# A change to a kernel

A Trainium2 kernel in raw Bass. Each change is traced through the code before it is run; then its result is given, and at the end why.

## The inputs

From the reference program:

~~~python
D_MODEL = 1024
BATCH = 1
SEQ = 2048
DEPTH = 1
CTX_LEN = 256
GRID_W = 64
D_INNER = 2 * D_MODEL
ATTN_WIDTH = D_INNER // 2
SSD_WIDTH = D_INNER - ATTN_WIDTH
HEAD_DIM = 64
N_Q_HEADS = ATTN_WIDTH // HEAD_DIM
N_KV_HEADS = 4
Q_PER_KV = N_Q_HEADS // N_KV_HEADS
KV_WIDTH = N_KV_HEADS * HEAD_DIM
SSD_HEAD_DIM = 64
SSD_HEADS = SSD_WIDTH // SSD_HEAD_DIM
SSD_GROUPS = 2
SSD_HEADS_PER_GROUP = SSD_HEADS // SSD_GROUPS
D_STATE = 128
GN = SSD_GROUPS * D_STATE
D_CONV = 5
CHUNK = 128
Q_BLOCK = 128
ROPE_THETA = 10000.0
ATTN_SCALE = HEAD_DIM ** -0.5
EPS = 1e-6
CONV_CH = SSD_WIDTH + 2 * GN
OFF_V = KV_WIDTH
OFF_XBC = 2 * KV_WIDTH
OFF_DT = OFF_XBC + CONV_CH
CTX_COLS = OFF_DT + 2 * SSD_HEADS
PROJ_COLS = CTX_COLS + 2 * ATTN_WIDTH + SSD_WIDTH
kernel_name = "hymba_ssd_gqa_axial_dit_layer"
_drawn_inputs = setup_inputs
def setup_inputs(seed: int = 0) -> dict:
    key = jax.random.key(seed)
    ks = jax.random.split(key, 20)
    f32 = jnp.float32
    nrm = lambda k, shape, s: jax.random.normal(k, shape, f32) * s
    dt0 = jnp.exp(jax.random.uniform(ks[9], (DEPTH, 2, SSD_HEADS), f32, math.log(1e-3), math.log(1e-1)))
    return {
        "x": nrm(ks[0], (BATCH, SEQ, D_MODEL), 1.0),
        "c": nrm(ks[1], (BATCH, D_MODEL), 1.0),
        "ctx": nrm(ks[2], (BATCH, CTX_LEN, D_MODEL), 1.0),
        "c_ctx": nrm(ks[3], (D_MODEL,), 1.0),
        "ada_w": nrm(ks[4], (DEPTH, D_MODEL, 3 * D_MODEL), 0.5 * D_MODEL ** -0.5),
        "ada_b": nrm(ks[5], (DEPTH, 3 * D_MODEL), 0.01),
        "norm_g": 1.0 + nrm(ks[6], (DEPTH, D_MODEL), 0.05),
        "w_in": nrm(ks[7], (DEPTH, D_MODEL, PROJ_COLS), D_MODEL ** -0.5),
        "conv_w": nrm(ks[8], (DEPTH, D_CONV, CONV_CH), D_CONV ** -0.5),
        "conv_b": nrm(ks[10], (DEPTH, CONV_CH), 0.01),
        "dt_bias": dt0 + jnp.log(-jnp.expm1(-dt0)),
        "a_log": jnp.log(jax.random.uniform(ks[11], (DEPTH, 2, SSD_HEADS), f32, 1.0, 16.0)),
        "d_skip": 1.0 + nrm(ks[12], (DEPTH, SSD_HEADS), 0.05),
        "q_norm_g": 1.0 + nrm(ks[13], (DEPTH, HEAD_DIM), 0.05),
        "k_norm_g": 1.0 + nrm(ks[14], (DEPTH, HEAD_DIM), 0.05),
        "ssd_norm_g": 1.0 + nrm(ks[15], (DEPTH, SSD_WIDTH), 0.05),
        "w_out": nrm(ks[16], (DEPTH, D_INNER, D_MODEL), D_INNER ** -0.5),
        "final_g": 1.0 + nrm(ks[17], (D_MODEL,), 0.05),
    }
def setup_inputs(seed=0):
    import zlib
    import numpy as np
    out = dict(_drawn_inputs(seed))
    spreads = {}
    factors = {'ctx': 8.0,
     'c_ctx': 8.0,
     'ada_b': 6.786,
     'norm_g': 3.672,
     'conv_b': 51.895,
     'd_skip': 64.0,
     'q_norm_g': 8.0,
     'k_norm_g': 8.0,
     'ssd_norm_g': 16.912}
    for name, (base, spread) in spreads.items():
        noise = np.random.default_rng([zlib.crc32(name.encode()), seed]).standard_normal(out[name].shape)
        drawn = base * np.exp(spread * noise) if base else spread * noise
        out[name] = __import__('jax').numpy.asarray(drawn.astype(out[name].dtype))
    for name, factor in factors.items():
        out[name] = (out[name] * factor).astype(out[name].dtype)
    return out
~~~

## The kernel

This version passes the check below. Parts that the changes do not touch are left out, as marked.

~~~python
from contextlib import ExitStack
import numpy as np
import concourse.bass as bass
from concourse import mybir
P = 128
D_MODEL = 1024
SEQ = 2048
CTX = 256
TOK = CTX + SEQ
GRID_W = 64
HEAD_DIM = 64
N_Q = 16
N_KV = 4
Q_PER_KV = N_Q // N_KV
# ... lines 15 to 23 left out
LAT_TILES = SEQ // P
TILES = TOK // P
# ... lines 26 to 38 left out
AX = mybir.AxisListType
# ... lines 40 to 43 left out
def bcast(ap, dims):
    return bass.AP(tensor=ap.tensor, offset=ap.offset, ap=[list(ap.ap[0])] + [list(d) for d in dims])
def stage_modulation(nc, sem, io, keep):
    with ExitStack() as ctx:
        def sb(name, shape, dt=F32):
            return ctx.enter_context(nc.sbuf_tensor(name, shape, dt))
        SLOTS, CW = 3, 512
        CHUNKS = 3 * D_MODEL // CW
        rows = sb("rows", [P, P])
# ... lines 53 to 64 left out
        block = ctx.enter_context(nc.Block())
# ... lines 66 to 100 left out
        def _(act):
            act.wait_ge(cols_ready, 1)
            act.activation(silu_c[:].rearrange("p j k -> p (j k)"), keep["cols"][:, 0:2 * KD],
                           ACT.Silu).then_inc(c_ready, 1)
# ... lines 105 to 116 left out
                dve.tensor_copy(keep["shift"][:, j], mod[:, 0:KD, j]).then_inc(vecs_ready, 1)
# ... lines 118 to 120 left out
def split(dve, w_raw, w_hi, w_lo, hi_done, count, lo_done):
    dve.tensor_copy(w_hi, w_raw).then_inc(hi_done, 1)
    dve.wait_ge(hi_done, count)
    dve.tensor_tensor(w_lo, w_raw, w_hi.bitcast(F32), ALU.subtract).then_inc(lo_done, 1)
def stage_hidden(nc, sem, io, keep, h_hi, h_lo):
    with ExitStack() as ctx:
        def sb(name, shape, dt=F32):
            return ctx.enter_context(nc.sbuf_tensor(name, shape, dt))
# ... lines 129 to 134 left out
        ps_x = [ctx.enter_context(nc.psum_tensor(f"ps_x{b}", [P, 512], F32)) for b in range(4)]
# ... lines 136 to 142 left out
        block = ctx.enter_context(nc.Block())
        @block.sync
        def _(sync):
            for g, (tiles, tok, which) in enumerate(groups):
                if g >= 2:
                    sync.wait_ge(x_turned, KD * (g - 1))
                src = x_ctx if g == 0 else x_lat[:, g - 1]
                sync.dma_start(xin[:, g % 2, 0:tiles], src).then_inc(x_landed[g % 2], 16)
# ... lines 151 to 212 left out
        self.src, self.count, self.tiles, self.n_tiles = src, count, tiles, len(tiles)
        def sb(name, shape, dt=F32):
            return ctx.enter_context(nc.sbuf_tensor(f"{tag}_{name}", shape, dt))
# ... lines 216 to 231 left out
    def split(self, dve, b, slot):
        dve.wait_ge(self.w_landed, (b + 1) * 16)
        dve.wait_ge(self.w_used, b + 1)
        split(dve, self.w_raw[:], self.w_hi[:, slot], self.w_lo[:, slot], self.w_hi_done, b + 1, self.w_split)
    def products(self, pe, h_hi, h_lo, b, slot, i):
        n, bank = b * self.n_tiles + i, self.acc[i % 4][:, 0:COLS_W]
# ... lines 238 to 252 left out
        stored = [sem(f"{tag}stored{s}") for s in range(RING)]
        block = ctx.enter_context(nc.Block())
# ... lines 255 to 258 left out
            def body(b, slot):
                if count > 1:
                    tm.load(sync, b + 1)
                for i in range(nt):
                    sync.wait_ge(tm.acc_free, b * nt + i + 5)
                    sync.dma_start(dst(b, i), out[:, i % RING]).then_inc(stored[i % RING], 16)
# ... lines 265 to 268 left out
        def _(pe):
            def body(b, slot):
                for i in range(nt):
                    tm.products(pe, h_hi, h_lo, b, slot, i)
                tm.used(pe)
            tm.blocks(pe, body)
        @block.scalar
        def _(act):
            act.sem_inc(tm.acc_free, 4)
            def body(b, slot):
                for i in range(nt):
                    n, s = b * nt + i, i % RING
                    act.wait_ge(tm.acc_done, n + 1)
                    act.wait_ge(stored[s], 16 * (b * (nt // RING) + i // RING))
                    act.activation(out[:, s], tm.acc[i % 4][:, 0:COLS_W], func).then_inc(tm.acc_free, 1)
            tm.blocks(act, body)
        @block.vector
        def _(dve):
            dve.sem_inc(tm.w_used, RING)
            tm.split(dve, 0, 0)
            if count > 1:
                tm.blocks(dve, lambda b, slot: tm.split(dve, b + 1, 1 - slot))
def stage_heads(nc, sem, io, keep, h_hi, h_lo, tag, src, count, tiles, gain, gain_scale, dst):
    with ExitStack() as ctx:
        def sb(name, shape, dt=F32):
            return ctx.enter_context(nc.sbuf_tensor(f"{tag}_{name}", shape, dt))
        tm = TokenMajor(nc, sem, ctx, tag, src, count, tiles)
        turn = [ctx.enter_context(nc.psum_tensor(f"{tag}_turn{b}", [P, 512], F32)) for b in range(RING)]
# ... lines 297 to 313 left out
        block = ctx.enter_context(nc.Block())
# ... lines 315 to 348 left out
            def body(b, slot):
                for i in range(nt):
                    tm.products(pe, h_hi, h_lo, b, slot, i)
                    if i >= 2:
                        turn_tile(b, i - 2)
                tm.used(pe)
                turn_tile(b, nt - 2)
                turn_tile(b, nt - 1)
# ... lines 357 to 377 left out
            def body(b, slot):
                for i in range(nt + 3):
                    if i < nt:
                        take(b, i)
                    if 1 <= i <= nt:
                        rms(b, i - 1)
                    if i >= 3:
                        hi(b, i - 3)
# ... lines 386 to 460 left out
        last = pe.matmul(bank, w_lo[:, k], h_hi[:, k, tok:tok + width], start=False, stop=(k == KD - 1))
# ... lines 462 to 464 left out
        def sb(name, shape, dt=F32):
            return ctx.enter_context(nc.sbuf_tensor("cm_" + name, shape, dt))
# ... lines 467 to 477 left out
        stored = [sem(f"cm_stored{s}") for s in range(RING)]
# ... lines 479 to 481 left out
        block = ctx.enter_context(nc.Block())
# ... lines 483 to 487 left out
        def _(sync):
            def load(src, m):
                sync.wait_ge(w_split, m)
                sync.dma_start(w_raw[:], src).then_inc(w_landed, 16)
            loop(sync, XBC_TILES, lambda m, s: load(w_xbc[:, m], m))
            loop(sync, GATE_TILES, lambda m, s: load(w_gate[:, m], m + XBC_TILES))
# ... lines 494 to 574 left out
        def sb(name, shape, dt=F32):
            return ctx.enter_context(nc.sbuf_tensor("dt_" + name, shape, dt))
        w_raw, w_hi, w_lo = sb("w_raw", [P, KD, P]), sb("w_hi", [P, KD, P], F32R), sb("w_lo", [P, KD, P], F32R)
        head = sb("head", [NH, 4])
        raw, soft = sb("raw", [NH, TOK]), sb("soft", [NH, TOK])
        sums = sb("sums", [NH, 2, TOK])
        ones = sb("ones", [NH, P])
        cols = sb("cols", [P, 5, TILES, NH])
        total = cols[:, 3]
# ... lines 584 to 592 left out
        block = ctx.enter_context(nc.Block())
# ... lines 594 to 679 left out
    def __init__(self, cols):
        self.dt, self.cs, self.e_cs, self.e_total, self.weight = [cols[:, a] for a in range(5)]
def spread(x, at, d, g=None):
    heads = SSD_HEADS if g is None else HEADS_PER_GROUP
# ... lines 684 to 692 left out
        def sb(name, shape, dt=F32):
            return ctx.enter_context(nc.sbuf_tensor("sb_" + name, shape, dt))
        xbc = sb("xbc", [P, 2, XBC_TILES, P])
        rows = sb("rows", [P, 2, WIDTH + GROUPS * D_STATE])
# ... lines 697 to 704 left out
        (cols_landed, turned, rows_done, xw_done, state_sum, off_done, yb_done, decay_done, state_done) = [
            sem("sb_" + x) for x in names]
        landed = [sem(f"sb_landed{s}") for s in range(2)]
        stored = [sem(f"sb_stored{s}") for s in range(2)]
        yb_stored = [sem(f"sb_yb_stored{s}") for s in range(2)]
        src = dram["xbc"].rearrange("m p (c t) -> c p m t", t=P)
        ROWS = WIDTH + GROUPS * D_STATE
        block = ctx.enter_context(nc.Block())
        def steps(eng, body):
            for n in range(CTX_TILES):
                body(n, CTX_TILES - 1 - n, n % 2, False)
            with eng.Fori(0, LAT_TILES - 1, 2) as i:
                for u in range(2):
                    body(CTX_TILES + i + u, i * -1 + (TILES - 1 - u), u, True)
        @block.sync
        def _(sync):
            sync.dma_start(cols[:].rearrange("p a c h -> p (a c h)"), dram["dtcols"]).then_inc(cols_landed, 16)
            def body(n, c, s, latent):
                if latent:
                    sync.wait_ge(state_sum, n - 1)
                sync.dma_start(xbc[:, s], src[c]).then_inc(landed[s], 16)
            steps(sync, body)
# ... lines 727 to 795 left out
def stage_ssd_forward(nc, sem, io, keep, dram, cols):
# ... lines 797 to 800 left out
    with ExitStack() as ctx:
        def sb(name, shape, dt=F32):
            return ctx.enter_context(nc.sbuf_tensor("sf_" + name, shape, dt))
        bc = sb("bc", [P, 2, 2 * GROUPS, P])
        rows = sb("rows", [P, 2, WIDTH + GROUPS * D_STATE])
# ... lines 806 to 832 left out
        block = ctx.enter_context(nc.Block())
# ... lines 834 to 893 left out
        def _(pe):
            def add_state(n, s):
                pe.wait_ge(S["xw_done"], n + 1)
                pe.wait_ge(S["state_done"], n)
                for g in range(GROUPS):
                    last = pe.matmul(ps_state[:, g * GW:(g + 1) * GW],
# ... lines 900 to 902 left out
            def first(c, s):
                pe.wait_ge(diag_landed[s], 24 * (c - s) + 48)
                pe.wait_ge(S["cb_masked"], 2 * c)
                for g in range(GROUPS):
                    last = pe.matmul(ps_cb[:, g * P:(g + 1) * P], bc[:, s, g], bc[:, s, GROUPS + g], start=True,
                                     stop=True)
                last.then_inc(S["cb_done"], 1)
            def second(c, s):
                pe.wait_ge(S["state_done"], c + CTX_TILES)
                pe.wait_ge(S["y_a"], 2 * c)
                for g in range(GROUPS):
                    last = pe.matmul(ps_off[:, g * GW:(g + 1) * GW], bc[:, s, GROUPS + g],
# ... lines 915 to 919 left out
                for g in range(GROUPS):
                    for h in range(HEADS_PER_GROUP - 1, -1, -1):
                        head = g * HEADS_PER_GROUP + h
                        lo = (head - (h > 0)) * HEAD_DIM
                        last = pe.matmul(ps_y[:, lo:(head + 1) * HEAD_DIM], w[:, s, head],
# ... lines 925 to 927 left out
                for part in range(2):
                    pe.wait_ge(S["lo_done"], 2 * c + part)
                    for m in range(4):
                        at = (4 * part + m) * P
                        last = pe.transpose(ps_turn[:, m * P:(m + 1) * P], y[:, at:at + P], keep["ident"][:])
# ... lines 933 to 935 left out
        def _(act):
            def first(c, s):
# ... lines 938 to 946 left out
            def second(c, s):
                act.wait_ge(S["y_gated"], c + 1)
                act.wait_ge(S["squared"], c)
                act.activation(junk[:], y[:], ACT.Square,
                               accum_out=keep["ss_y"][:, bass.ds(c, 1)]).then_inc(S["squared"], 1)
# ... lines 952 to 964 left out
        def _(dve):
# ... lines 966 to 978 left out
            def decay(n, chunk):
                dve.wait_ge(S["state_done"], n)
                dve.tensor_tensor(by_head(decayed[:]), by_head(state[:]), spread(f.e_total, chunk, 0),
                                  ALU.mult).then_inc(S["decay_done"], 1)
# ... lines 983 to 988 left out
            def first(c, s):
                dve.wait_ge(S["cb_done"], c + 1)
                dve.wait_ge(S["w_done"], c)
                for d in range(2):
                    dve.tensor_tensor(cb[:, d], ps_cb[:, 0:GROUPS * P].rearrange("p (g t) -> p g t", t=P),
                                      bcast(masks[:, d], [(0, GROUPS), (1, P)]), ALU.mult).then_inc(S["cb_masked"], 1)
# ... lines 995 to 998 left out
                for h in range(SSD_HEADS):
                    dve.wait_ge(S["w_b"], SSD_HEADS * c + h + 1)
                    dve.scalar_tensor_tensor(w[:, s, h], cb[:, 0, h // HEADS_PER_GROUP],
                                             f.dt[:, c + CTX_TILES, h:h + 1], w[:, s, h], ALU.mult,
                                             ALU.add).then_inc(S["w_sum"], 1)
                dve.wait_ge(S["w_exp"], c + 1)
                dve.wait_ge(S["w_sum"], SSD_HEADS * (c + 1))
                dve.tensor_tensor(w[:, s], w[:, s], sums_f[:, s], ALU.mult).then_inc(S["w_done"], 1)
            def second(c, s):
# ... lines 1008 to 1013 left out
                dve.wait_ge(S["turned"], 2 * c)
                for g in range(GROUPS):
                    cut = slice(g * GW, (g + 1) * GW)
                    dve.tensor_tensor(by_head(y[:, cut]), by_head(ps_off[:, cut]), spread(f.e_cs, chunk, 0, g),
                                      ALU.mult).then_inc(S["y_a"], 1)
                advance(n, chunk)
                dve.wait_ge(S["y_diag"], c + 1)
                dve.wait_ge(S["y_a"], 2 * c + 2)
                dve.tensor_tensor(y[:], y[:], ps_y[:], ALU.add).then_inc(S["y_b"], 1)
                dve.wait_ge(S["skip_done"], c + 1)
                dve.wait_ge(S["y_b"], c + 1)
                dve.tensor_tensor(y[:], y[:], skip_x[:], ALU.add).then_inc(S["y_c"], 1)
                dve.wait_ge(S["y_c"], c + 1)
                dve.tensor_tensor(y[:], y[:], z[:, s], ALU.mult).then_inc(S["y_gated"], 1)
                for part in range(2):
                    dve.wait_ge(S["hi_done"], 2 * c + part + 1)
                    dve.wait_ge(S["stored_lo"], 16 * c)
                    cut = slice(part * 512, (part + 1) * 512)
                    dve.tensor_tensor(t_lo[:, cut], ps_turn[:], t_hi[:, cut].bitcast(F32),
# ... lines 1033 to 1274 stand in the diff
    with ExitStack() as ctx:
        def sb(name, shape, dt=F32):
            return ctx.enter_context(nc.sbuf_tensor("ou_" + name, shape, dt))
        w_raw = sb("w_raw", [P, 2, D_MODEL])
        w_hi, w_lo = sb("w_hi", [P, K2, D_MODEL], F32R), sb("w_lo", [P, K2, D_MODEL], F32R)
        gate, final = sb("gate", [P, D_MODEL]), sb("final", [P, D_MODEL])
        yt = sb("yt", [P, 2, 2, K2, P], F32R)
        x, junk = sb("x", [P, 2, D_MODEL]), sb("junk", [P, D_MODEL])
        part, part2 = sb("part", [P, D_MODEL]), sb("part2", [P, D_MODEL])
        rms_y, rstd_y = sb("rms_y", [P, LAT_TILES]), sb("rstd_y", [P, LAT_TILES])
        ss, rms, rstd = sb("ss", [P, 1]), sb("rms", [P, 1]), sb("rstd", [P, 1])
        ps = [[ctx.enter_context(nc.psum_tensor(f"ou_ps{s}{h}", [P, 2 * HALF], F32)) for h in range(2)]
              for s in range(2)]
        names = ("consts", "w_scaled", "w_hi_done", "w_split", "y_rms", "y_rstd", "attn_done", "ssd_done", "part_done",
                 "mixed", "added", "squared", "rms_done", "rstd_done", "normed")
        (consts, w_scaled, w_hi_done, w_split, y_rms, y_rstd, attn_done, ssd_done, part_done, mixed, added, squared,
# ... lines 1291 to 1293 left out
        stored = [sem(f"ou_stored{s}") for s in range(2)]
# ... lines 1295 to 1298 left out
        block = ctx.enter_context(nc.Block())
        def tiles(eng, body):
            with eng.Fori(0, LAT_TILES - 1, 2) as i:
# ... lines 1302 to 1304 left out
        def _(sync):
            sync.dma_start(gate[:], keep["gate_dram"].unsqueeze(0).broadcast_to([P, D_MODEL])).then_inc(consts, 16)
            sync.dma_start(final[:], io["final_g"].unsqueeze(0).broadcast_to([P, D_MODEL])).then_inc(consts, 16)
            for k in range(K2):
                if k >= 2:
                    sync.wait_ge(w_split, k - 1)
                sync.dma_start(w_raw[:, k % 2], w_src[k]).then_inc(w_landed[k % 2], 16)
        @block.gpsimd
        def _(pool):
            def load(n, s):
                pool.wait_ge(ssd_done, n + 1)
                pool.wait_ge(stored[s], 8 * (n - s))
                for half, src in enumerate(srcs):
                    for a in range(2):
                        pool.dma_start(yt[:, s, a, half * KD:(half + 1) * KD].bitcast(F32), src[n, a]).then_inc(
# ... lines 1320 to 1323 left out
        def _(pe):
            pe.sem_inc(ssd_done, 2)
            def body(n, s):
                pe.wait_ge(landed[s], 40 * (n - s) + 80)
                pe.wait_ge(mixed, n + 1)
                for half in range(2):
                    for k in range(half * KD, (half + 1) * KD):
                        pe.wait_ge(w_split, k + 1)
                        for a, w in ((0, w_hi), (0, w_lo), (1, w_hi)):
                            for c in range(2):
                                last = pe.matmul(ps[s][half][:, c * HALF:(c + 1) * HALF], yt[:, s, a, k],
# ... lines 1335 to 1360 left out
        def _(dve):
# ... lines 1362 to 1364 left out
            for k in range(K2):
# ... lines 1366 to 1369 left out
                else:
                    row = ROW_SSDG + k - KD
# ... lines 1372 to 1392 left out
def build(nc, io, out):
    with ExitStack() as ctx:
        made = []
        def sem(name):
            made.append(nc.alloc_semaphore(name=name))
            return made[-1]
# ... lines 1399 to 1402 left out
        def sb(name, shape, dt=F32):
            return ctx.enter_context(nc.sbuf_tensor(name, shape, dt))
        def scratch(name, shape):
            return nc.dram_tensor(name, shape, F32).ap()
        NH = 2 * SSD_HEADS
        dram = {
            "xbc": scratch("xbc_t", [XBC_TILES, P, TOK]), "gate": scratch("gate_t", [WIDTH // P, P, SEQ]),
            "z": scratch("z_rows", [LAT_TILES, P, WIDTH]), "v": scratch("v_rows", [TILES, P, N_KV * HEAD_DIM]),
            "k": scratch("k_t", [2, N_KV, HEAD_DIM, TOK]), "q": scratch("q_t", [2, N_Q, HEAD_DIM, SEQ]),
            "cs": scratch("cs_rows", [NH, TOK]), "dtcols": scratch("dt_factors", [P, 5 * TILES * NH]),
            "x": scratch("x_rows", [TILES, P, WIDTH]), "b": scratch("b_rows", [TILES, P, GROUPS * D_STATE]),
# ... lines 1414 to 1416 left out
        keep = {"ident": sb("ident", [P, P]), "cols": sb("cols", [P, P]), "shift": sb("shift", [P, 2, KD]),
                "scale": sb("scale", [P, 2, KD]), "eps": sb("eps", [P, 1]), "one": sb("one", [P, 1]),
                "pick": sb("pick", [P, 2, P]), "ss_y": sb("ss_y", [P, LAT_TILES]),
                "gate_dram": scratch("gate_vec", [D_MODEL])}
        stage_modulation(nc, sem, io, keep)
        with ExitStack() as hs:
            h_hi = hs.enter_context(nc.sbuf_tensor("h_hi", [P, KD, TOK], F32R))
# ... lines 1424 to 1452 left out
    ident = np.eye(P, dtype=np.float32)
# ... lines 1454 to 1487 left out
~~~

## The check

Each version is built for the chip and then run in the instruction-level simulator with its race detector on. The run must end, and the outputs must be finite and agree with the reference within bounds. A version can fail by a data race, a semaphore race, a deadlock, NaN or inf, wrong values, a read of memory that it has not written, or a refusal by the build. The simulator fills memory that was never written with NaN and refuses most reads of bytes that still belong to an earlier tile.

## Change 1, to the kernel above

~~~diff
--- before.py
+++ after.py
@@ -1033,242 +1033,325 @@
                                       ALU.subtract).then_inc(S["lo_done"], 1)
             steps(dve, context, first, second)
 def stage_attention(nc, sem, io, keep, dram):
-    N_G, ODD = N_KV, HEAD_DIM
+    HEADS_Q = Q_PER_KV * P
+    GROUPS_ALL = LAT_TILES * N_KV
     CHUNKS = [(0, 1024), (1024, 1024), (2048, TOK - 2048)]
-    UNITS = [(0, 4), (4, 4), (8, 4), (12, 4), (16, 2)]
-    ON_ACT = (0, 2, 4)
-    PAIRS = TILES // 2
+    N_CH = Q_PER_KV * len(CHUNKS)
+    POOL_TILES = 12
+    SHIFT_ROW, ODD = HEAD_DIM, HEAD_DIM
+    FOLD_AT, SHIFT_AT = 1, 13
     with ExitStack() as ctx:
         def sb(name, shape, dt=F32):
             return ctx.enter_context(nc.sbuf_tensor("at_" + name, shape, dt))
-        k_hi, k_lo = sb("k_hi", [P, N_KV, TOK], F32R), sb("k_lo", [P, N_KV, TOK], F32R)
+        k_hi = sb("k_hi", [P, N_KV, TOK], F32R)
+        k_lo = sb("k_lo", [P, N_KV, TOK], F32R)
         v = sb("v", [P, TILES, N_KV * HEAD_DIM])
-        q = sb("q", [P, 2, Q_PER_KV, P], F32R)
+        q = sb("q", [P, N_KV, Q_PER_KV, P], F32R)
+        q_shift = sb("q_shift", [P, N_KV, Q_PER_KV, P], F32R)
         gate = sb("gate", [P, 2, 2, P])
-        prob = sb("prob", [P, 2, TOK])
-        prob_t = sb("prob_t", [P, 2, TILES, Q_PER_KV * P])
-        top, neg_top = sb("top", [P, 2, 3]), sb("neg_top", [P, 2])
-        sums = sb("sums", [P, 2, Q_PER_KV, 3])
-        total, recip = sb("total", [P, 2, Q_PER_KV]), sb("recip", [P, 2, Q_PER_KV])
-        diag = sb("diag", [P, Q_PER_KV, P])
-        halves = sb("halves", [P, Q_PER_KV * P])
-        fold, ones = sb("fold", [P, HEAD_DIM]), sb("ones", [P, HEAD_DIM])
-        gated, o32 = sb("gated", [P, 2 * P]), sb("o32", [P, 2 * P])
+        prob = sb("prob", [P, 2, TILES, HEADS_Q])
+        top, neg_top = sb("top", [P, Q_PER_KV, len(CHUNKS)]), sb("neg_top", [P, Q_PER_KV])
+        diag = sb("diag", [P, Q_PER_KV, P], F32R)
+        sum_pool, sum_dve = sb("sum_pool", [P, 2 * HEADS_Q]), sb("sum_dve", [P, 2 * HEADS_Q])
+        sum_all = sb("sum_all", [P, HEADS_Q])
+        folded_pool, halves = sb("folded_pool", [P, HEADS_Q]), sb("halves", [P, HEADS_Q])
+        fold, ones, ones_r = sb("fold", [P, HEAD_DIM]), sb("ones", [P, P]), sb("ones_r", [P, P], F32R)
+        from_fold = sb("from_fold", [P, HEADS_Q])
+        gated, recip = sb("gated", [P, 2 * P]), sb("recip", [P, 2 * P])
         o_hi, o_lo = sb("o_hi", [P, 2, 2 * P], F32R), sb("o_lo", [P, 2, 2 * P], F32R)
-        scores = ctx.enter_context(nc.psum_tensor("at_scores", [P, 5 * 512], F32))
-        turn = [ctx.enter_context(nc.psum_tensor(f"at_turn{b}", [P, 512], F32)) for b in range(2)]
-        ps_o = ctx.enter_context(nc.psum_tensor("at_ps_o", [P, 512], F32))
-        names = ("kv_landed", "consts", "scored", "chunk_top", "top_done", "exp_done", "turned", "act_read",
-                 "dve_read", "pv_done", "halves_done", "total_done", "recip_done", "diag_done", "folded",
-                 "gated_done", "o32_done", "hi_done", "lo_done", "q_used")
-        (kv_landed, consts, scored, chunk_top, top_done, exp_done, turned, act_read, dve_read, pv_done, halves_done,
-         total_done, recip_done, diag_done, folded, gated_done, o32_done, hi_done, lo_done, q_used) = [
-             sem("at_" + x) for x in names]
-        q_landed = [sem(f"at_q_landed{s}") for s in range(2)]
+        ps_max = ctx.enter_context(nc.psum_tensor("at_ps_max", [P, 2 * 1024], F32))
+        ps_s = ctx.enter_context(nc.psum_tensor("at_ps_s", [P, 2 * HEADS_Q], F32))
+        ps_o = ctx.enter_context(nc.psum_tensor("at_ps_o", [P, HEADS_Q], F32))
+        ps_x = ctx.enter_context(nc.psum_tensor("at_ps_x", [P, HEADS_Q], F32))
+        names = ("kv_landed", "blank", "row_of_ones", "consts", "max_scored", "chunk_top", "top_done", "diag_done", "spread_done",
+                 "shift_done", "scored", "exp_done", "pv_done", "halves_done", "pool_added", "pool_sum", "dve_added",
+                 "sum_done", "folded", "read_fold", "recip_done", "gated_done", "o32_done", "hi_done", "lo_done")
+        (kv_landed, blank, row_of_ones, consts, max_scored, chunk_top, top_done, diag_done, spread_done, shift_done, scored,
+         exp_done, pv_done, halves_done, pool_added, pool_sum, dve_added, sum_done, folded,
+         read_fold, recip_done, gated_done, o32_done, hi_done, lo_done) = [sem("at_" + x) for x in names]
+        q_landed = [sem(f"at_q_landed{s}") for s in range(N_KV)]
         gate_landed = [sem(f"at_gate_landed{s}") for s in range(2)]
         stored = [sem(f"at_stored{s}") for s in range(2)]
-        q_src = dram["q"].rearrange("s (g r) d (n t) -> n g s d r t", r=Q_PER_KV, t=P)
+        q_src = dram["q"].rearrange("s (g r) d (n t) -> s n g d r t", r=Q_PER_KV, t=P)
         gate_src = dram["gate"].rearrange("(g j) p (n t) -> n g p j t", j=2, t=P)
         o_dst = dram["ya"].rearrange("s (g j) p (n t) -> s n g p j t", j=2, t=P)
         block = ctx.enter_context(nc.Block())
         class Step:
-            def __init__(self, n, g, r):
-                self.n, self.g, self.r, self.group, self.head = n, g, r, n * N_G + g, (n * N_G + g) * Q_PER_KV + r
+            def __init__(self, n, g, counter=None):
+                self.n, self.g, self.m, self.counter = n, g, n * N_KV + g, counter
                 known = isinstance(n, int)
-                heads = LAT_TILES * N_Q
-                self.scores = not known or self.head < heads
-                self.turn = not known or 1 <= self.head <= heads
-                self.pv = not known or 1 <= self.group <= heads // Q_PER_KV
-                self.fold = r == 0 and (not known or 2 <= self.group <= heads // Q_PER_KV + 1)
-                self.s = r % 2
-                self.gs = g % 2
+                self.maxima = not known or self.m + 2 < GROUPS_ALL
+                self.shift = not known or -1 <= self.m and self.m + 1 < GROUPS_ALL
+                self.scores = not known or 0 <= self.m < GROUPS_ALL
+                self.pv = not known or 1 <= self.m <= GROUPS_ALL
+                self.fold = not known or 2 <= self.m <= GROUPS_ALL + 1
+                self.s = g % 2
+            def at(self, d):
+                return self.n + (self.g + d) // N_KV, (self.g + d) % N_KV
+            def of(self, x, d):
+                ahead, g = divmod(self.g + d, N_KV)
+                return x[self.n + ahead, g] if self.counter is None else x[1 + ahead:][self.counter, g]
+            def later(self, m):
+                return not isinstance(self.n, int) or self.m >= m
         def steps(eng, body):
-            def tile(n):
-                for g in range(N_G):
-                    for r in range(Q_PER_KV):
-                        body(Step(n, g, r))
-            tile(0)
-            with eng.Fori(1, LAT_TILES) as n:
-                tile(n)
-            for g in range(2):
-                for r in range(Q_PER_KV if g == 0 else 1):
-                    body(Step(LAT_TILES, g, r))
+            for g in range(-2, N_KV):
+                body(Step(0, g))
+            with eng.Fori(0, LAT_TILES - 2) as before:
+                for g in range(N_KV):
+                    body(Step(before + 1, g, before))
+            for g in range(N_KV + 2):
+                body(Step(LAT_TILES - 1, g))
         @block.sync
         def _(sync):
-            for half in range(2):
-                rows = slice(half * HEAD_DIM, (half + 1) * HEAD_DIM)
-                for part, dst in ((0, k_hi), (1, k_lo)):
-                    sync.dma_start(dst[rows].bitcast(F32), dram["k"][part].rearrange("g d t -> d g t")).then_inc(
-                        kv_landed, 16)
+            src = [dram["k"][a].rearrange("g d t -> d g t") for a in range(2)]
+            sync.wait_ge(blank, 2)
+            sync.dma_start(k_hi[0:HEAD_DIM].bitcast(F32), src[0]).then_inc(kv_landed, 16)
+            sync.dma_start(k_hi[HEAD_DIM:P].bitcast(F32), src[0]).then_inc(kv_landed, 16)
+            sync.dma_start(k_lo[0:HEAD_DIM].bitcast(F32), src[1]).then_inc(kv_landed, 16)
             sync.dma_start(v[:], dram["v"].rearrange("t p c -> p t c")).then_inc(kv_landed, 16)
+            def load_q(st, d):
+                g = (st.g + d) % N_KV
+                for dst, part in ((q[0:HEAD_DIM], 0), (q[HEAD_DIM:P], 1), (q_shift[0:HEAD_DIM], 0)):
+                    sync.dma_start(dst[:, g].bitcast(F32), st.of(q_src[part], d)).then_inc(q_landed[g], 16)
+            load_q(Step(0, -2), 2)
             def body(st):
-                if st.scores and st.r == 0:
-                    if not isinstance(st.n, int) or st.group >= 2:
-                        sync.wait_ge(q_used, st.group - 1)
-                    for part in range(2):
-                        sync.dma_start(q[part * HEAD_DIM:(part + 1) * HEAD_DIM, st.gs].bitcast(F32),
-                                       q_src[st.n, st.g, part]).then_inc(q_landed[st.gs], 16)
+                if not isinstance(st.n, int) or st.m + 3 < GROUPS_ALL:
+                    if st.later(1):
+                        sync.wait_ge(scored, TILES * st.m)
+                    load_q(st, 3)
+                if st.pv:
+                    if st.later(3):
+                        sync.wait_ge(gated_done, st.m - 2)
+                    sync.dma_start(gate[:, 1 - st.s], st.of(gate_src, -1)).then_inc(
+                        gate_landed[1 - st.s], 16)
                 if st.fold:
-                    n, g = (st.n, st.g - 2) if st.g >= 2 else (st.n - 1, st.g + 2)
                     for part, done, src in ((0, hi_done, o_hi), (1, lo_done, o_lo)):
-                        sync.wait_ge(done, st.group - 1)
-                        sync.dma_start(o_dst[part, n, g], src[:, st.gs].bitcast(F32).rearrange(
-                            "p (j t) -> p j t", t=P)).then_inc(stored[st.gs], 16)
-                if st.scores and st.r == 0:
-                    sync.dma_start(gate[:, st.gs], gate_src[st.n, st.g]).then_inc(gate_landed[st.gs], 16)
+                        sync.wait_ge(done, st.m - 1)
+                        sync.dma_start(st.of(o_dst[part], -2), src[:, st.s].bitcast(F32).rearrange(
+                            "p (j t) -> p j t", t=P)).then_inc(stored[st.s], 16)
             steps(sync, body)
             for s in range(2):
-                sync.wait_ge(stored[s], 16 * LAT_TILES * N_G)
+                sync.wait_ge(stored[s], 16 * GROUPS_ALL)
+        @block.gpsimd
+        def _(pool):
+            pool.memset(k_lo[HEAD_DIM:P].bitcast(F32), 0.0).then_inc(blank, 1)
+            pool.memset(q_shift[HEAD_DIM:P].bitcast(F32), 0.0).then_inc(blank, 1)
+            pool.wait_ge(blank, 2)
+            pool.memset(k_lo[SHIFT_ROW:SHIFT_ROW + 1].bitcast(F32), 1.0).then_inc(row_of_ones, 1)
+            def divide_and_gate(st):
+                m = st.m - 2
+                pool.wait_ge(read_fold, m + 1)
+                pool.wait_ge(gate_landed[st.s], 16 * (st.n * 2 + st.g // 2))
+                if st.later(3):
+                    pool.wait_ge(lo_done, m)
+                pool.tensor_tensor(gated[:], from_fold[:, 0:2 * P], gate[:, st.s].rearrange("p j t -> p (j t)"),
+                                   ALU.mult).then_inc(gated_done, 1)
+                pool.wait_ge(recip_done, m + 1)
+                pool.wait_ge(gated_done, m + 1)
+                pool.tensor_tensor(gated[:], gated[:], recip[:], ALU.mult).then_inc(o32_done, 1)
+            def body(st):
+                if st.fold and not st.scores:
+                    divide_and_gate(st)
+                if not st.scores:
+                    return
+                p = prob[:, st.s].rearrange("p t c -> p (t c)")
+                W, adds = 2 * HEADS_Q, POOL_TILES // 2 - 1
+                for a in range(adds):
+                    pool.wait_ge(exp_done, TILES * st.m + 2 * a + 4)
+                    if a or st.later(1):
+                        pool.wait_ge(pool_added, adds * st.m + a)
+                    if a == 0 and st.later(1):
+                        pool.wait_ge(pool_sum, st.m)
+                    left = p[:, 0:W] if a == 0 else sum_pool[:]
+                    pool.tensor_tensor(sum_pool[:], left, p[:, (a + 1) * W:(a + 2) * W], ALU.add).then_inc(
+                        pool_added, 1)
+                    if a == 0 and st.fold:
+                        divide_and_gate(st)
+                pool.wait_ge(pool_added, adds * (st.m + 1))
+                if st.later(1):
+                    pool.wait_ge(sum_done, st.m)
+                pool.tensor_tensor(folded_pool[:], sum_pool[:, 0:HEADS_Q], sum_pool[:, HEADS_Q:W],
+                                   ALU.add).then_inc(pool_sum, 1)
+            steps(pool, body)
         @block.tensor
         def _(pe):
-            pe.wait_ge(kv_landed, 5 * 16)
-            pe.wait_ge(consts, 2)
-            def score(st):
-                if st.r == 0:
-                    pe.wait_ge(q_landed[st.gs], 32 * (st.n * 2 + st.g // 2 + 1))
-                for x, (key, width) in enumerate(CHUNKS):
-                    if not isinstance(st.n, int) or st.head > 0:
-                        pe.wait_ge(exp_done, 3 * (st.head - 1) + x + 1)
-                    for at in range(key, key + width, 512):
-                        w = min(512, TOK - at)
-                        pe.matmul(scores[:, at:at + w], q[:, st.gs, st.r], k_hi[:, st.g, at:at + w],
-                                  start=True, stop=False)
-                        last = pe.matmul(scores[:, at:at + w], q[:, st.gs, st.r], k_lo[:, st.g, at:at + w],
-                                         start=False, stop=True)
-                    last.then_inc(scored, 1)
-                if st.r == Q_PER_KV - 1:
-                    pe.wait_ge(scored, 3 * st.head + 3)
-                    pe.sem_inc(q_used, 1)
-            def turn_unit(st, u):
-                j, (t0, count) = st.head - 1, UNITS[u]
-                pe.wait_ge(exp_done, 3 * j + (t0 * P) // 1024 + 1)
-                if u in (0, 3):
-                    pe.wait_ge(dve_read, 2 * j + (u == 3))
-                else:
-                    pe.wait_ge(act_read, 3 * j + {1: 0, 2: 1, 4: 2}[u])
-                bank, prev = turn[(5 * ((st.g * Q_PER_KV + st.r - 1) % N_Q) + u) % 2], 1 - st.s
-                for t in range(t0, t0 + count):
-                    last = pe.transpose(bank[:, (t - t0) * P:(t - t0 + 1) * P], prob[:, prev, t * P:(t + 1) * P],
-                                        keep["ident"][:])
-                last.then_inc(turned, 1)
-            def pv_pair(st, pair):
-                grp, prev = st.group - 1, 1 - st.gs
-                g = (st.g - 1) % N_G
-                if pair == 0:
-                    pe.wait_ge(act_read, 3 * Q_PER_KV * (grp + 1))
-                    pe.wait_ge(dve_read, 2 * Q_PER_KV * (grp + 1))
-                    pe.wait_ge(o32_done, grp)
+            pe.wait_ge(kv_landed, 4 * 16)
+            pe.wait_ge(row_of_ones, 1)
+            pe.wait_ge(consts, 3)
+            def score(st, u):
+                if u == 0:
+                    pe.wait_ge(shift_done, st.m + 1)
+                if st.later(1) or u >= 2:
+                    pe.wait_ge(exp_done, TILES * st.m + u - 1)
+                bank = ps_s[:, (u % 2) * HEADS_Q:(u % 2 + 1) * HEADS_Q]
+                for k, x, first in ((k_hi, q, True), (k_lo, q_shift, False)):
+                    last = pe.matmul(bank, k[:, st.g, u * P:(u + 1) * P], x[:, st.g].rearrange("p r t -> p (r t)"),
+                                     start=first, stop=not first)
+                last.then_inc(scored, 1)
+            def score_for_max(st, c):
+                g = (st.g + 2) % N_KV
+                key, width = CHUNKS[c % len(CHUNKS)]
+                if c == 0:
+                    pe.wait_ge(q_landed[g], 48 * (st.at(2)[0] + 1))
+                if st.later(-1) or c >= 2:
+                    pe.wait_ge(chunk_top, N_CH * (st.m + 2) + c - 1)
+                for at in range(0, width, 512):
+                    w = min(512, width - at)
+                    to = (c % 2) * 1024 + at
+                    last = pe.matmul(ps_max[:, to:to + w], q[:, g, c // len(CHUNKS)],
+                                     k_hi[:, g, key + at:key + at + w], start=True, stop=True)
+                last.then_inc(max_scored, 1)
+            def spread_shift(st):
+                pe.wait_ge(diag_done, st.m + 2)
+                if st.fold:
+                    pe.wait_ge(read_fold, st.m - 1)
+                pe.matmul(ps_x[:], ones_r[:], diag[:].rearrange("p r t -> p (r t)"), start=True,
+                          stop=True).then_inc(spread_done, 1)
+            def add_values(st, u):
+                g, s = (st.g - 1) % N_KV, 1 - st.s
+                if u == 1:
+                    pe.wait_ge(exp_done, TILES * st.m)
+                    if st.fold:
+                        pe.wait_ge(halves_done, st.m - 1)
                 for odd in range(2):
                     last = pe.matmul(ps_o[odd * ODD:odd * ODD + HEAD_DIM, :],
-                                     v[:, 2 * pair + odd, g * HEAD_DIM:(g + 1) * HEAD_DIM],
-                                     prob_t[:, prev, 2 * pair + odd], start=(pair == 0), stop=(pair == PAIRS - 1))
-                if pair == PAIRS - 1:
+                                     v[:, u - 1 + odd, g * HEAD_DIM:(g + 1) * HEAD_DIM], prob[:, s, u - 1 + odd],
+                                     start=(u == 1), stop=(u == TILES - 1))
+                if u == TILES - 1:
                     last.then_inc(pv_done, 1)
             def fold_group(st):
-                grp = st.group - 2
-                pe.wait_ge(halves_done, grp + 1)
-                pe.wait_ge(diag_done, Q_PER_KV * (grp + 1))
-                for what, rhs in ((fold, halves), (ones, diag[:].rearrange("p h t -> p (h t)"))):
+                pe.wait_ge(halves_done, st.m - 1)
+                pe.wait_ge(sum_done, st.m - 1)
+                if st.scores:
+                    pe.wait_ge(shift_done, st.m + 1)
+                else:
+                    pe.wait_ge(read_fold, st.m - 2)
+                for what, rhs in ((fold[:], halves), (ones[:, 0:HEAD_DIM], sum_all)):
                     for h in range(Q_PER_KV):
                         rows = slice((h % 2) * ODD, (h % 2) * ODD + HEAD_DIM)
-                        at = (what is ones) * 2 * P + (h // 2) * P
-                        last = pe.matmul(ps_o[rows, at:at + P], what[:], rhs[:, h * P:(h + 1) * P],
+                        at = (rhs is sum_all) * 2 * P + (h // 2) * P
+                        last = pe.matmul(ps_x[rows, at:at + P], what, rhs[:, h * P:(h + 1) * P],
                                          start=True, stop=True)
                 last.then_inc(folded, 1)
             def body(st):
-                if st.scores:
-                    score(st)
-                for u in range(len(UNITS)):
-                    if st.turn:
-                        turn_unit(st, u)
-                    if st.pv and st.r >= 1 and u in (0, 2, 4):
-                        pv_pair(st, 3 * (st.r - 1) + u // 2)
-                if st.fold:
-                    fold_group(st)
+                for u in range(TILES):
+                    if st.scores:
+                        score(st, u)
+                    if st.maxima and u % 3 != 2:
+                        score_for_max(st, 2 * (u // 3) + u % 3)
+                    if st.pv and u % 2:
+                        add_values(st, u)
+                    if st.fold and u == FOLD_AT:
+                        fold_group(st)
+                    if st.shift and u == SHIFT_AT:
+                        spread_shift(st)
             steps(pe, body)
-        def read_unit(eng, st, u, done):
-            j, (t0, count) = st.head - 1, UNITS[u]
-            gs = st.gs if st.r else 1 - st.gs
-            r = (st.r - 1) % Q_PER_KV
-            bank = turn[(5 * ((st.g * Q_PER_KV + st.r - 1) % N_Q) + u) % 2]
-            eng.wait_ge(turned, 5 * j + u + 1)
-            grp = st.group if st.r else st.group - 1
-            if not isinstance(st.n, int) or grp >= 2:
-                eng.wait_ge(pv_done, grp - 1)
-            dst = prob_t[:, gs, t0:t0 + count, r * P:(r + 1) * P]
-            src = bank[:, 0:count * P].rearrange("p (t q) -> p t q", q=P)
-            if done is act_read:
-                eng.activation(dst, src, ACT.Copy).then_inc(done, 1)
-            else:
-                eng.tensor_copy(dst, src).then_inc(done, 1)
         @block.scalar
         def _(act):
             def body(st):
-                for x, (key, width) in enumerate(CHUNKS):
-                    if st.turn:
-                        read_unit(act, st, ON_ACT[x], act_read)
+                if st.fold:
+                    act.wait_ge(pv_done, st.m - 1)
+                    if st.later(3):
+                        act.wait_ge(folded, st.m - 2)
+                    act.activation(halves[:], ps_o[:], ACT.Copy).then_inc(halves_done, 1)
                     if st.scores:
-                        act.wait_ge(top_done, st.head + 1)
-                        act.activation(prob[:, st.s, key:key + width], scores[:, key:key + width], ACT.Exp,
-                                       bias=neg_top[:, st.s:st.s + 1],
-                                       accum_out=sums[:, st.gs, st.r, x:x + 1]).then_inc(exp_done, 1)
+                        act.wait_ge(sum_done, st.m - 1)
+                for u in range(TILES):
+                    if st.scores:
+                        act.wait_ge(scored, TILES * st.m + u + 1)
+                        act.activation(prob[:, st.s, u], ps_s[:, (u % 2) * HEADS_Q:(u % 2 + 1) * HEADS_Q],
+                                       ACT.Exp).then_inc(exp_done, 1)
+                    if st.fold and u == FOLD_AT + 1:
+                        act.wait_ge(folded, st.m - 1)
+                        if st.later(3):
+                            act.wait_ge(o32_done, st.m - 2)
+                            act.wait_ge(recip_done, st.m - 2)
+                        act.activation(from_fold[:], ps_x[:], ACT.Copy).then_inc(read_fold, 1)
+                    if st.shift and u == SHIFT_AT + 1:
+                        row = slice(SHIFT_ROW, SHIFT_ROW + 1)
+                        act.wait_ge(spread_done, st.m + 2)
+                        act.activation(q_shift[row, (st.g + 1) % N_KV].rearrange("p r t -> p (r t)"), ps_x[row],
+                                       ACT.Copy).then_inc(shift_done, 1)
             steps(act, body)
         @block.vector
         def _(dve):
             dve.tensor_tensor(fold[:], keep["ident"][:, 0:HEAD_DIM], keep["ident"][:, HEAD_DIM:P],
                               ALU.add).then_inc(consts, 1)
             dve.memset(ones[:], 1.0).then_inc(consts, 1)
-            def maximum(st):
-                for x, (key, width) in enumerate(CHUNKS):
-                    dve.wait_ge(scored, 3 * st.head + x + 1)
-                    dve.tensor_reduce(top[:, st.s, x:x + 1], scores[:, key:key + width], AX.X,
-                                      ALU.max).then_inc(chunk_top, 1)
-                dve.wait_ge(chunk_top, 3 * st.head + 3)
-                if not isinstance(st.n, int) or st.head >= 2:
-                    dve.wait_ge(exp_done, 3 * (st.head - 1))
-                dve.tensor_reduce(neg_top[:, st.s:st.s + 1], top[:, st.s], AX.X, ALU.max,
-                                  negate=True).then_inc(top_done, 1)
-            def reciprocals(st):
-                grp, gs = st.group - 1, 1 - st.gs
-                dve.wait_ge(exp_done, 3 * Q_PER_KV * (grp + 1))
-                dve.tensor_reduce(total[:, gs], sums[:, gs], AX.X, ALU.add).then_inc(total_done, 1)
-                dve.wait_ge(total_done, grp + 1)
-                dve.reciprocal(recip[:, gs], total[:, gs]).then_inc(recip_done, 1)
-                dve.wait_ge(recip_done, grp + 1)
-                dve.wait_ge(folded, grp)
-                for h in range(Q_PER_KV):
-                    dve.tensor_scalar(diag[:, h], keep["ident"][:], recip[:, gs, h:h + 1], None,
-                                      ALU.mult).then_inc(diag_done, 1)
-            def take_halves(st):
-                grp = st.group - 2
-                dve.wait_ge(pv_done, grp + 1)
-                dve.wait_ge(folded, grp)
-                dve.tensor_copy(halves[:], ps_o[:]).then_inc(halves_done, 1)
-            def finish(st):
-                grp, gs = st.group - 2, st.gs
-                uses = 16 * (st.n * 2 + st.g // 2)
-                dve.wait_ge(folded, grp + 1)
-                dve.wait_ge(gate_landed[gs], uses)
-                dve.tensor_tensor(gated[:], ps_o[:, 0:2 * P], gate[:, gs].rearrange("p j t -> p (j t)"),
-                                  ALU.mult).then_inc(gated_done, 1)
-                dve.wait_ge(gated_done, grp + 1)
-                dve.wait_ge(lo_done, grp)
-                dve.tensor_tensor(o32[:], gated[:], ps_o[:, 2 * P:4 * P], ALU.mult).then_inc(o32_done, 1)
-                dve.wait_ge(o32_done, grp + 1)
-                dve.wait_ge(stored[gs], 2 * uses - 32)
-                split(dve, o32[:], o_hi[:, gs], o_lo[:, gs], hi_done, grp + 1, lo_done)
+            dve.wait_ge(consts, 2)
+            dve.tensor_copy(ones_r[:], ones[:]).then_inc(consts, 1)
+            def chunk_max(st, c):
+                r, x = c // len(CHUNKS), c % len(CHUNKS)
+                dve.wait_ge(max_scored, N_CH * (st.m + 2) + c + 1)
+                if c == 0 and st.later(-1):
+                    dve.wait_ge(top_done, st.m + 2)
+                to = (c % 2) * 1024
+                dve.tensor_reduce(top[:, r, x:x + 1], ps_max[:, to:to + CHUNKS[x][1]], AX.X, ALU.max).then_inc(
+                    chunk_top, 1)
+            def query_maxima(st):
+                dve.wait_ge(chunk_top, N_CH * (st.m + 2))
+                if st.later(0):
+                    dve.wait_ge(diag_done, st.m + 1)
+                dve.tensor_reduce(neg_top[:], top[:], AX.X, ALU.max, negate=True).then_inc(top_done, 1)
+            def shift_diagonals(st):
+                dve.wait_ge(top_done, st.m + 2)
+                if st.later(0):
+                    dve.wait_ge(spread_done, st.m + 1)
+                dve.tensor_tensor(diag[:], bcast(keep["ident"][:], [(0, Q_PER_KV), (1, P)]),
+                                  bcast(neg_top[:], [(1, Q_PER_KV), (0, P)]), ALU.mult).then_inc(diag_done, 1)
+            def first_sum(st):
+                W, t0 = 2 * HEADS_Q, POOL_TILES
+                dve.wait_ge(exp_done, TILES * st.m + t0 + 4)
+                if st.later(1):
+                    dve.wait_ge(sum_done, st.m)
+                p = prob[:, st.s].rearrange("p t c -> p (t c)")[:, t0 * HEADS_Q:]
+                dve.tensor_tensor(sum_dve[:], p[:, 0:W], p[:, W:2 * W], ALU.add).then_inc(dve_added, 1)
+            def late_sum(st, part):
+                W, t0 = 2 * HEADS_Q, POOL_TILES + 4
+                p = prob[:, 1 - st.s].rearrange("p t c -> p (t c)")[:, t0 * HEADS_Q:]
+                dve.wait_ge(dve_added, 3 * st.m - 2 + part)
+                if part == 0:
+                    dve.wait_ge(exp_done, TILES * st.m)
+                    dve.tensor_tensor(sum_dve[:], sum_dve[:], p[:, 0:W], ALU.add).then_inc(dve_added, 1)
+                elif part == 1:
+                    dve.wait_ge(pool_sum, st.m)
+                    dve.tensor_tensor(sum_dve[:, 0:HEADS_Q], sum_dve[:, 0:HEADS_Q], folded_pool[:],
+                                      ALU.add).then_inc(dve_added, 1)
+                else:
+                    if st.later(2):
+                        dve.wait_ge(folded, st.m - 1)
+                    dve.tensor_tensor(sum_all[:], sum_dve[:, 0:HEADS_Q], sum_dve[:, HEADS_Q:W], ALU.add).then_inc(
+                        sum_done, 1)
+            def split_output(st, part):
+                m = st.m - 2
+                if part == 0:
+                    dve.wait_ge(read_fold, m + 1)
+                    if st.later(3):
+                        dve.wait_ge(o32_done, m)
+                    dve.reciprocal(recip[:], from_fold[:, 2 * P:4 * P]).then_inc(recip_done, 1)
+                elif part == 1:
+                    dve.wait_ge(o32_done, m + 1)
+                    if st.later(4):
+                        dve.wait_ge(stored[st.s], 16 * (st.m - st.s) - 32)
+                    dve.tensor_copy(o_hi[:, st.s], gated[:]).then_inc(hi_done, 1)
+                else:
+                    dve.wait_ge(hi_done, m + 1)
+                    dve.tensor_tensor(o_lo[:, st.s], gated[:], o_hi[:, st.s].bitcast(F32), ALU.subtract).then_inc(
+                        lo_done, 1)
             def body(st):
+                if st.shift:
+                    query_maxima(st)
+                for c in range(N_CH):
+                    if st.maxima:
+                        chunk_max(st, c)
+                    if st.shift and c == 0:
+                        shift_diagonals(st)
+                    if st.pv and 1 <= c <= 3:
+                        late_sum(st, c - 1)
+                    if st.fold and c in (5, 8, 9):
+                        split_output(st, (5, 8, 9).index(c))
                 if st.scores:
-                    maximum(st)
-                if st.fold:
-                    take_halves(st)
-                for u in (1, 3):
-                    if st.turn:
-                        read_unit(dve, st, u, dve_read)
-                if st.r == 1 and st.pv:
-                    reciprocals(st)
-                if st.fold:
-                    finish(st)
+                    first_sum(st)
             steps(dve, body)
 def stage_out(nc, sem, io, keep, dram, out):
     K2, HALF = 2 * WIDTH // P, 512
~~~

### Trace

1. Hunks in order.
- Constants: HEADS_Q = 512, GROUPS_ALL = 64, N_CH = 12, POOL_TILES = 12, FOLD_AT = 1, SHIFT_AT = 13.
- SBUF: `prob` becomes [P,2,18,512], `q` gets four slots. New are `q_shift`, the sum buffers, `from_fold` and `ones_r`. `prob_t` goes.
- PSUM: `ps_max` four banks, `ps_s` two, `ps_o` one, `ps_x` one.
- All semaphores renamed; `Step` and `steps` run groups m = -2..65.
- Sync loads q three ahead, gate one ahead, and stores two behind. A gpsimd block is new.
- PE computes transposed scores and maxima; ACT does exp; DVE does maxima, shift and part of the sums.

2. Space. PSUM is 4+2+1+1 = 8 banks, as many as before. SBUF per partition: k 73728, v 18432, q and q_shift 16384, gate 2048, prob 73728, top and neg_top 64, diag 2048, sum_pool and sum_dve 8192, sum_all 2048, folded_pool and halves 4096, fold/ones/ones_r 1280, from_fold 2048, gated and recip 2048, o_hi and o_lo 4096. The sum is 210240. The printed `keep` adds 512+512+64+64+4+4+1024+64 = 2248, giving 212488. The Trainium skill gives about 208 KiB usable, about 212,800, so about 300 bytes remain, enough for rounding the small tensors to 32 bytes. Could another buffer be live? The left-out build lines cannot be judged; the printed `keep` shows none. It fits on the printed lines.

3. Trips. The old code used `Fori(1, LAT_TILES)` followed by tile 16, so the end is exclusive. `Fori(0, 14)` gives n = 1..14, with m = 4..59 all true for every flag; m = -2..3 and 60..65 are unrolled. `of` in the loop with d=3, g=3: ahead 1, `x[2:][before]` reaches 15. With d=-2, g=0: `x[0:][before]`, n-1. Both in range.

4. Mathematics. `k_hi` holds k hi in both halves, q holds hi and lo; `k_lo` rows 0-63 times `q_shift` rows 0-63 add lo·hi. Row 64 is 1.0 times the shift, rows 65-127 are zero on both sides. The shift is one value for all keys of a query, so its F32R rounding cancels in the division; leaving k_lo out of the maximum only moves it slightly. `ones_r`ᵀ·`diag` yields neg_top[t,r] in every row, and ACT copies row 64 of `ps_x` to row 64. The dropped lo·lo term is tiny. Exponents stay near or below 0, so no inf.

5. First writes. Who writes `q_shift` row 64 and rows 65-127 before PE reads? Pool memsets, `blank` 2, then row 64 of `k_lo` and `row_of_ones`; PE waits `row_of_ones` 1. ACT's write follows `spread_done`, which follows that wait. The DMAs touch only rows 0-63. `kv_landed` is awaited at its full 64. Pool waits for `blank` before rewriting the row, as the skill's GPSIMD page demands for writes not ordered across cores.

6. q slots. At m=1 sync loads group 4 into slot 0 after `scored` ≥ 18, that is all of group 0. In general slot (m-1)%4 was last read by group m-1, complete at 18m; its maxima matmuls are earlier in PE order and MATMULs complete in order. `q_landed[g]` gains 48 per load and is waited at 48·(n'+1); the next load on that slot cannot start before that wait passed, so no foreign increment meets it.

7. Scores. Group m tile u waits `exp_done` ≥ 18m+u-1: u=0 at m=1 needs 17, tile 16 of group 0, the last even user of bank 0. u=1 needs 18. `shift_done` ≥ m+1: m=0 needs 1, made by ACT at step -1, u=14. Correct.

8. Maxima. u%3≠2 gives c = 0..11 over u = 0..16. The half c%2 was last used two chunks earlier, `chunk_top` ≥ 12(m+2)+c-1. First trip m=-2: c=0,1 unguarded, c=2 waits 1. `top` is rewritten only after `top_done` ≥ m+2, reached by `query_maxima` in the same step; `neg_top` waits `diag_done`, `diag` waits `spread_done` m+1.

9. `ps_x` has two uses. Spread at u=13 waits `read_fold` ≥ m-1 when folding; at m=0,1 the earlier spread was read before `shift_done` 1, 2, awaited by score u=0. The fold waits `shift_done` ≥ m+1 in scoring steps, and at m=64 `read_fold` ≥ 62, the copy of step 63. Every quadrant and column is written: h picks rows 0 or 64 and columns 0 or 128, plus 256 for the sums. ACT therefore reads no unwritten PSUM.

10. `prob` reuse. ACT at step m≥2 overwrites group m-2 after `pv_done` ≥ m-1 and `sum_done` ≥ m-1. The second includes Pool's reads through `pool_sum` in `late_sum` part 1, and DVE's own. `ps_o` is restarted after `halves_done` ≥ m-1; `halves` is rewritten after `folded` ≥ m-2.

11. Sums. Pool a=0..4 covers tiles 0-11, waits 18m+4 to 18m+12. DVE takes 12-15 (wait 18m+16) and 16-17 (wait 18(m+1), written as 18m a step later). `dve_added` is 1 after the first sum of group 0; at m=1 parts wait 1, 2, 3, each in reach. At m=64: 190, 191, 192. `folded_pool` is rewritten only after `sum_done` ≥ m, `sum_all` after `folded` ≥ m-1.

12. Output. `from_fold` is rewritten after `o32_done` and `recip_done` of the previous group; `gated` after `lo_done`; `recip` after `o32_done`. Gate: at m=2, 16·1 on slot 0, loaded by sync at step 1 for group 0; at m=65 16·32. `stored[s]` at m=4: 32, group 0's two stores. The end waits 1024 = 32 groups × 32. GpSimd operands are all SBUF; ACT reads PSUM for it.

13. Is there a cycle? Step m: ACT halves need PE's step m-1 values and folded m-2; PE at u=1 folds after halves and sum m-1. DVE c=3 waits folded m-1, whose chain ends at u=1 with nothing from DVE of step m beyond earlier chunks. ACT's `read_fold` after exp 2 needs that fold and Pool's step m-1. Pool's gate waits DVE c=5, which needs PE u=7, exp 5. DVE's final wait for exp 15 needs PE u=15, whose maxima chunk 10 needs chunk 8 read. PE u=13 needs diag from c=0. Sync at step m+1 waits scored 18(m+1); the q it loads serves step m+2 maxima. All point backwards. At m=64,65 Pool takes the early `divide_and_gate`, and DVE's fold parts still run.

14. Legality. Matmul moving widths are at most 512, outputs one bank, F32R is paired with F32R (`ones_r` and `diag`) and F32 with F32. Start partitions are 0 or 64.

15. Weighing. No fault followed from any step. The riskiest new access is ACT's write over `prob` while Pool and DVE still sum, closed by `act.wait_ge(sum_done, st.m - 1)`. The remaining doubt is the SBUF margin of about 300 bytes. The forecast is that the version will pass.

Verdict before the run: it passes the check (chance of passing: 86 in 100).

### Result

The version passed the check.

## Why change 1 passed

A near version was refused by the build:

~~~text
AssertionError: tensor_tensor on nc.gpsimd: divide with in0 dt.float32, in1 dt.float32 and out dt.float32 has no Pool-engine datapath: with a floating-point out the Pool engine runs only pow, or add, subtract and mult on floating-point inputs (neuron-cc: NCC_IBIR766 "the Pool engine only supports pow/add/subtract/mult for float TensorTensor", or NCC_IXCG966 / NCC_IXCG083 when in0 is a 32- or 64-bit integer); use nc.vector.tensor_tensor
  line 1174, in _: steps(pool, body)
  line 1095, in steps: body(Step(0, g))
  line 1168, in body: divide_and_gate(st)
  line 1143, in divide_and_gate: pool.tensor_tensor(divided[:], from_fold[:, 0:2 * P], from_fold[:, 2 * P:4 * P],
~~~

From that version to this one (the hunks that bear on the fault; 5 others are left out):

~~~diff
--- before.py
+++ after.py
@@ -1139,14 +1142,12 @@
                 m = st.m - 2
                 pool.wait_ge(read_fold, m + 1)
-                if st.later(3):
-                    pool.wait_ge(gated_done, m)
-                pool.tensor_tensor(divided[:], from_fold[:, 0:2 * P], from_fold[:, 2 * P:4 * P],
-                                   ALU.divide).then_inc(divided_done, 1)
-                pool.wait_ge(divided_done, m + 1)
                 pool.wait_ge(gate_landed[st.s], 16 * (st.n * 2 + st.g // 2))
                 if st.later(3):
                     pool.wait_ge(lo_done, m)
-                pool.tensor_tensor(o32[:], divided[:], gate[:, st.s].rearrange("p j t -> p (j t)"),
+                pool.tensor_tensor(gated[:], from_fold[:, 0:2 * P], gate[:, st.s].rearrange("p j t -> p (j t)"),
                                    ALU.mult).then_inc(gated_done, 1)
+                pool.wait_ge(recip_done, m + 1)
+                pool.wait_ge(gated_done, m + 1)
+                pool.tensor_tensor(gated[:], gated[:], recip[:], ALU.mult).then_inc(o32_done, 1)
             def body(st):
                 if st.fold and not st.scores:
@@ -1264,5 +1265,6 @@
                         act.wait_ge(folded, st.m - 1)
                         if st.later(3):
-                            act.wait_ge(divided_done, st.m - 2)
+                            act.wait_ge(o32_done, st.m - 2)
+                            act.wait_ge(recip_done, st.m - 2)
                         act.activation(from_fold[:], ps_x[:], ACT.Copy).then_inc(read_fold, 1)
                     if st.shift and u == SHIFT_AT + 1:
@@ -1324,11 +1326,16 @@
                 m = st.m - 2
                 if part == 0:
-                    dve.wait_ge(gated_done, m + 1)
+                    dve.wait_ge(read_fold, m + 1)
+                    if st.later(3):
+                        dve.wait_ge(o32_done, m)
+                    dve.reciprocal(recip[:], from_fold[:, 2 * P:4 * P]).then_inc(recip_done, 1)
+                elif part == 1:
+                    dve.wait_ge(o32_done, m + 1)
                     if st.later(4):
                         dve.wait_ge(stored[st.s], 16 * (st.m - st.s) - 32)
-                    dve.tensor_copy(o_hi[:, st.s], o32[:]).then_inc(hi_done, 1)
+                    dve.tensor_copy(o_hi[:, st.s], gated[:]).then_inc(hi_done, 1)
                 else:
                     dve.wait_ge(hi_done, m + 1)
-                    dve.tensor_tensor(o_lo[:, st.s], o32[:], o_hi[:, st.s].bitcast(F32), ALU.subtract).then_inc(
+                    dve.tensor_tensor(o_lo[:, st.s], gated[:], o_hi[:, st.s].bitcast(F32), ALU.subtract).then_inc(
                         lo_done, 1)
             def body(st):
@@ -1342,6 +1349,6 @@
                     if st.pv and 1 <= c <= 3:
                         late_sum(st, c - 1)
-                    if st.fold and c in (6, 7):
-                        split_output(st, c - 6)
+                    if st.fold and c in (5, 8, 9):
+                        split_output(st, (5, 8, 9).index(c))
                 if st.scores:
                     first_sum(st)
~~~

The place that could most easily have broken is the softmax division moved onto GpSimd. The near version issued `pool.tensor_tensor(divided[:], from_fold[:, 0:2 * P], from_fold[:, 2 * P:4 * P],` with `ALU.divide`. The build refused it at `Step(0, g)`: in `tensor_tensor` with float32 inputs and output the Pool engine runs only pow, add, subtract and mult. That rule comes from the message.

Here `divide_and_gate` holds two multiplications, and the other new Pool arithmetic is `ALU.add`. The division became `dve.reciprocal(recip[:], from_fold[:, 2 * P:4 * P]).then_inc(recip_done, 1)`, and `pool.tensor_tensor(gated[:], gated[:], recip[:], ALU.mult).then_inc(o32_done, 1)` uses it.

The split adds a hand-off between engines. `pool.wait_ge(recip_done, m + 1)` and `pool.wait_ge(gated_done, m + 1)` order the second product. `dve.wait_ge(o32_done, m)` keeps `recip` until the previous group was multiplied. `from_fold` now has two readers, so ACT waits for both `o32_done` and `recip_done` at `st.m - 2` before overwriting it.

The reciprocal is issued at c = 5, and the DVE's wait for the finished product comes at c = 8. That wait meets no cycle: Pool's first product needs `read_fold`, the gate load and the previous group's `lo_done`, its second the reciprocal of c = 5, and in a scoring step the add before them needs the exp of tiles 0 to 3. None of these waits for the DVE past c = 5 of the same step.

On a chip. No chip run of this version is shown, and a pass in the simulator leaves that open.

The trace in hindsight. The forecast was right, with one gap: no step asked whether Pool can run each ALU operation. Step 12 came nearest, giving the right orderings of `from_fold`, `gated` and `recip`, but for Pool legality it tested only "GpSimd operands are all SBUF". Step 14 covers matmuls alone.

Step 1 is false in two places. "All semaphores renamed" does not hold, since `kv_landed`, `scored`, `exp_done`, `folded` and others keep their names. "Gate one ahead" does not hold either, since `st.of(gate_src, -1)` loads the gate of group m-1 at step m, one step before its use.

Step 5 is false in "as the skill's GPSIMD page demands for writes not ordered across cores". The page's warning is about a read of partitions that a different core wrote. Both memsets of `k_lo` start at partition 64, so counted from the start the same core writes row 64.

The counts 210240, 212488, and 190 to 192 hold on recount. Step 2 rested on left-out build lines; the pass settles that the buffers fit.

To carry over. When elementwise work moves to GpSimd, check each ALU operation against the ones it supports for float operands, besides checking that operands are in SBUF. When a division is then split with the Vector engine, recheck the waits of every reader of the shared buffers.
